# A change to a kernel

A Trainium2 kernel in raw Bass. Each change is traced through the code before it is run; then its result is given, and at the end why.

## The inputs

From the reference program:

~~~python
D_MODEL = 1024
BATCH = 1
SEQ = 256
DEPTH = 1
NSA_HEADS = 8
NSA_KV_HEADS = 2
NSA_HEAD_DIM = 64
CMP_BLOCK = 32
CMP_STRIDE = 16
CMP_HIDDEN = 256
SEL_BLOCK = 64
SEL_TOPK = 8
WINDOW = 512
Q_BLOCK = 64
FORCE_BONUS = 1e4
GLA_HEADS = 4
GLA_KEY_DIM = 64
GLA_VAL_DIM = 128
GLA_CHUNK = 64
GLA_GATE_RANK = 16
GLA_TAU = 16.0
ROPE_THETA = 500000.0
ROPE_DIM = NSA_HEAD_DIM // 4
N_EXPERTS = 32
TOP_K = 4
D_FF = 1024
SWIGLU_LIMIT = 7.0
SWIGLU_ALPHA = 1.702
EXPERT_BLOCK = 256
EPS = 1e-6
NEG_INF = -1e30
NSA_WIDTH = NSA_HEADS * NSA_HEAD_DIM
NSA_KV_WIDTH = NSA_KV_HEADS * NSA_HEAD_DIM
GLA_KEY_WIDTH = GLA_HEADS * GLA_KEY_DIM
GLA_WIDTH = GLA_HEADS * GLA_VAL_DIM
IN_SIZES = (NSA_WIDTH, NSA_KV_WIDTH, NSA_KV_WIDTH, NSA_KV_WIDTH, NSA_KV_WIDTH, NSA_KV_WIDTH, NSA_KV_WIDTH,
            NSA_HEADS * 3, GLA_KEY_WIDTH, GLA_KEY_WIDTH, GLA_WIDTH, GLA_GATE_RANK, GLA_WIDTH)
IN_WIDTH = sum(IN_SIZES)
kernel_name = 'hybrid_nsa_gla_moe_block'
~~~

The reference program's inputs, by name, type and shape:

~~~text
x: float32 [1, 256, 1024]
positions: int32 [1, 256]
norm1_g: float32 [1, 1024]
w_in: float32 [1, 1024, 2856]
nsa_q_norm_g: float32 [1, 64]
nsa_k_norm_g: float32 [1, 3, 64]
cmp_pos_k: float32 [1, 32, 64]
cmp_w1_k: float32 [1, 2048, 256]
cmp_w2_k: float32 [1, 256, 64]
cmp_pos_v: float32 [1, 32, 64]
cmp_w1_v: float32 [1, 2048, 256]
cmp_w2_v: float32 [1, 256, 64]
gla_w_gate: float32 [1, 16, 256]
gla_b_gate: float32 [1, 256]
gla_norm_g: float32 [1, 128]
w_out: float32 [1, 1024, 1024]
norm2_g: float32 [1, 1024]
w_router: float32 [1, 1024, 32]
b_router: float32 [1, 32]
w_gate_up: float32 [1, 32, 1024, 2048]
b_gate_up: float32 [1, 32, 2048]
w_down: float32 [1, 32, 1024, 1024]
b_down: float32 [1, 32, 1024]
~~~

## The kernel

This version passes the check below. Parts that the changes do not touch are left out, as marked.

~~~python
import math
import numpy as np
import concourse.bass as bass
from concourse import mybir
from contextlib import ExitStack
F32 = mybir.dt.float32
F32R = mybir.dt.float32r
I32 = mybir.dt.int32
ALU = mybir.AluOpType
ACT = mybir.ActivationFunctionType
AX = mybir.AxisListType
P = 128
S, D = 256, 1024
NT = S // P
DK = D // P
DH = 64
HKV, G = 2, 4
HQ = HKV * G
# ... lines 19 to 24 left out
E, TOPK, FF = 32, 4, 1024
CAP = 64
# ... lines 27 to 32 left out
IN_PIECES = [(0, 512), (512, 1024), (1024, 1304), (1304, 1816), (1816, 2328), (2328, 2856)]
NF = len(IN_PIECES) + 4
NSLOT = 6
SLOTW = [max([512] + [b - a for a, b in IN_PIECES[i::NSLOT]]) * DK for i in range(NSLOT)]
PIECES = 6
UP_COLS = [0, FF, 512, FF + 512]
UNITS = [(0, 1), (2, 3), (4, 5), (6,)]
NU = len(UNITS)
NV = NU - 1
SPLIT = sum(len(u) for u in UNITS)
RING = 2
PROJ = [("q", 0, 512), ("kv", 512, 512), ("w", 1024, 280), ("gqk", 1304, 512), ("gv", 1816, 512),
        ("glr", 2328, 16), ("gr", 2344, 512)]
# ... lines 46 to 52 stand in the diff
FILLER = -3e38
MAGIC = 12582912.0
TWO_PI = (6.28125, 0.0019340515136718750, 2 * math.pi - 6.28125 - 0.0019340515136718750)
PI32 = 3.1415925
def decoder_layer(nc, x, positions, norm1_g, w_in, nsa_q_norm_g, nsa_k_norm_g, cmp_pos_k, cmp_w1_k, cmp_w2_k,
                  cmp_pos_v, cmp_w1_v, cmp_w2_v, gla_w_gate, gla_b_gate, gla_norm_g, w_out, norm2_g,
                  w_router, b_router, w_gate_up, b_gate_up, w_down, b_down, out):
    ctx = ExitStack()
    with ctx:
        place = [(nc.sbuf_base + 31) // 32 * 32]
        def at(name, shape, dt, offset):
            return nc.alloc_sbuf_tensor_at(name, shape, dt, offset=offset)
# ... lines 65 to 70 left out
        ident = sb("ident", [P, P])
        ones = sb("ones", [P, P])
# ... lines 73 to 77 left out
        bias_t = sb("bias_t", [P, 2 * FF // P, E])
        rounds_f = sb("rounds_f", [P, 4])
        rounds_i = sb("rounds_i", [P, 1], I32)
        token = sb("token", [P, 4])
# ... lines 82 to 85 left out
        gu = sb("gu", [P, 2, 512])
# ... lines 87 to 89 left out
        a_hl = sb("a_hl", [P, DK, 2 * CAP], F32R)
        onehot = sb("onehot", [P, NT, CAP], F32R)
        pgr = sb("pgr", [P, NT, 2, CAP])
        pgw = sb("pgw", [P, NT, 2, CAP])
        pgt = sb("pgt", [P, S], F32R)
        gslot = sb("gslot", [P, 1])
        yh = sb("yh", [P, D], F32R)
        yl = sb("yl", [P, D], F32R)
        loop_end = place[0]
        place[0] = shared
        xr = sb("xr", [P, NT, D])
        xn_at = place[0]
        xn = sb("xn", [P, NT, D])
        xt_at = place[0]
# ... lines 104 to 117 left out
        kst_at = place[0]
# ... lines 119 to 122 left out
        pt_at = place[0]
        pt = sb("pt", [P, 2, 2 * G * P])
# ... lines 125 to 129 left out
        wrt = sb("wrt", [P, DK, E])
        brt = sb("brt", [P, E])
# ... lines 132 to 136 left out
        stri = sb("stri", [P, P])
# ... lines 138 to 157 left out
        st = sb("st", [P, 800])
        assert place[0] <= nc.sbuf_usable_end, (place[0], nc.sbuf_usable_end)
        assert loop_end <= loga_at
        g1b = at("g1b", [P, D], F32, sq_at)
        junk = at("junk", [P, D], F32, qt_at)
# ... lines 163 to 169 stand in the diff
        sgr = at("sgr", [P, NT, 512], F32, en_at)
# ... lines 171 to 177 stand in the diff
        pcs = at("pcs", [P, NT, G, DH], F32, sq_at + 4096)
        rtmp = at("rtmp", [P, 4, 12, RD // 2], F32, hid_at)
        otmp = at("otmp", [P, G * DH], F32, sq_at + 3072)
        otmp2 = at("otmp2", [P, NT, G * DH], F32, en_at)
        osum = rr[:, :, 0:HQ, :]
        go = gqk
        qd, kd, kstate = gqk[:, :, 0:256], en, es
        banks = [ctx.enter_context(nc.psum_tensor(f"bank{i}", [P, 512], F32)) for i in range(8)]
        t_bank, x_bank = banks[6], banks[7]
        st_used = [0]
        def stc(*shape):
            n = int(np.prod(shape))
            v = st[:, st_used[0]:st_used[0] + n]
            st_used[0] += n
            if len(shape) == 2:
                v = v.rearrange("p (a b) -> p a b", b=shape[1])
            if len(shape) == 3:
                v = v.rearrange("p (a b c) -> p a b c", b=shape[1], c=shape[2])
            return v
        ms_x, rs_x, nw_x = stc(NT), stc(NT), stc(NT)
        ms_r, rs_r, nw_r = stc(NT, 12), stc(NT, 12), stc(NT, 12)
# ... lines 199 to 204 stand in the diff
        lg, lgm = stc(NT, E + TOPK), stc(NT, E + TOPK)
# ... lines 206 to 219 stand in the diff
        def slot(i, width):
            return stage[i % NSLOT][:, 0:DK * width].rearrange("p (k n) -> p k n", k=DK)
        def front_slot(i):
            if i < len(IN_PIECES):
                return slot(i, IN_PIECES[i][1] - IN_PIECES[i][0])
            return slot(i, 512)
        def comp_slot(i):
            return stage[i % NSLOT][:, 0:16 * HID].rearrange("p (k n) -> p k n", k=16)
        def front_arrived(eng, i):
            eng.wait_ge(s[f"stage{i % NSLOT}"], 16 * (i // NSLOT + 1))
# ... lines 230 to 241 left out
        def front_used(eng, i):
            if i < len(IN_PIECES):
                eng.wait_ge(s["proj_full"], NT * (i + 1 + (i == len(IN_PIECES) - 1)))
            elif i < len(IN_PIECES) + 2:
                eng.wait_ge(s["h_full"], i - len(IN_PIECES) + 1)
            else:
                eng.wait_ge(s["wo_full"], NT * (i - len(IN_PIECES) - 1))
        block = ctx.enter_context(nc.Block())
        @block.sync
        def _(sp):
            for ti in range(NT):
                sp.dma_start(xr[:, ti, :], x[0, ti * P:(ti + 1) * P, :]).then_inc(s["x"], 16)
            sp.dma_start(g1b[:], norm1_g[0].partition_broadcast(P)).then_inc(s["g1"], 16)
            for i in range(NF):
# ... lines 256 to 259 left out
                if i < len(IN_PIECES):
                    src, dst = split_k(w_in[0])[:, :, IN_PIECES[i][0]:IN_PIECES[i][1]], front_slot(i)
                elif i < len(IN_PIECES) + 2:
                    src = split_k((cmp_w1_k, cmp_w1_v)[i - len(IN_PIECES)][0])
                    dst = comp_slot(i)
                else:
                    m = i - len(IN_PIECES) - 2
                    src, dst = split_k(w_out[0])[:, :, 512 * m:512 * (m + 1)], front_slot(i)
                sp.dma_start(dst, src).then_inc(s[f"stage{i % NSLOT}"], 16)
# ... lines 269 to 271 left out
            sp.wait_ge(s["rounds"], 1)
# ... lines 273 to 283 left out
        def _(pool):
# ... lines 285 to 310 left out
            for dst, src in small:
                pool.dma_start(dst, src, allow_slow_non_contiguous=True).then_inc(s["small"], 16)
# ... lines 313 to 326 left out
            step(nc.gpsimd.memset(blk[0:CH, 0:CH], 1.0))
            step(nc.gpsimd.memset(blk[CH:P, CH:P], 1.0))
            step(nc.gpsimd.memset(stri[:], 1.0))
            select(stri[:], ALU.is_gt, 0.0, 0, [[1, P]], -1)
            step(nc.gpsimd.iota(iota_i[:], [[1, CAP]], base=0, channel_multiplier=0))
# ... lines 332 to 338 stand in the diff
                ks = UNITS[-1]
                pool.wait_ge(s["wh"], it * (PIECES * NU) + (j + 1) * NU)
                nc.gpsimd.tensor_tensor(wl[:, j % RING, ks[0]:ks[-1] + 1, :], slot(NF + j, 512)[:, ks[0]:ks[-1] + 1, :],
                                        wh[:, j % RING, ks[0]:ks[-1] + 1, :].bitcast(F32), ALU.subtract)\
                    .then_inc(s["wl_pool"], 1)
            pool.wait_ge(s["rounds"], 1)
            last_step = pool.value_load(rounds_i[0:1, 0:1], min_val=E - 1, max_val=ROUNDS * E - 1)
            with pool.Fori(0, last_step + 1) as it:
                for j in range(PIECES):
                    split_low(it, j)
        @block.scalar
        def _(act):
            n_act = [0]
            def rstd(what, a, r):
                act.wait_ge(s["ms_" + what], 1)
                link(nc.scalar.activation(r, a, ACT.Ln))
                nc.scalar.activation(r, r, ACT.Exp, scale=-0.5).then_inc(s["rs_" + what], 1)
            def link(ins):
                n_act[0] += 1
                ins.then_inc(s["act"], 1)
                act.wait_ge(s["act"], n_act[0])
# ... lines 360 to 390 left out
            def evac_pt(i):
# ... lines 392 to 394 left out
                last.then_inc(s["pts"], 1)
            def exps(i):
                br, ti, h = GROUPS[i]
                keys = P * (ti + 1)
                act.wait_ge(s["nmax"], i + 1)
                for g in range(G):
                    v = pb[:, i % 2, g * keys:(g + 1) * keys]
                    nc.scalar.activation(v, v, ACT.Exp, bias=smax[:, i, g:g + 1], scale=SCALE,
                                         accum_out=sden[:, i, g:g + 1]).then_inc(s["pexp"], 1)
# ... lines 404 to 409 left out
            nc.scalar.activation(rope[:, 3, :, :], rope[:, 0, :, :], ACT.Sin, scale=0.5).then_inc(s["sin"], 1)
# ... lines 411 to 419 left out
            for q in range(3):
# ... lines 421 to 424 left out
                else:
                    nc.scalar.copy(kst[:], banks[4][:].rearrange("p (b t) -> p b t", b=2)).then_inc(s["qrt"], 1)
# ... lines 427 to 441 left out
            nc.scalar.copy(post[:], banks[6][:, 0:32].rearrange("p (c k) -> p c k", c=2)).then_inc(s["post"], 1)
# ... lines 443 to 445 left out
            nc.scalar.copy(glrt[0:16, :], banks[7][0:16, 0:S]).then_inc(s["glrt"], 1)
# ... lines 447 to 451 left out
            nc.scalar.activation(en[:], en[:], ACT.Ln, bias=1.0).then_inc(s["e1"], 1)
# ... lines 453 to 459 left out
            nc.scalar.activation(en[:], b, ACT.Exp, scale=-1.0).then_inc(s["bexp"], 1)
# ... lines 461 to 464 left out
            act.wait_ge(s["dec_full"], 1)
            nc.scalar.activation(dect[:], banks[7][:, 0:8].rearrange("p (h c) -> p h c", h=2), ACT.Exp)\
                .then_inc(s["dec"], 1)
            for t, b in ((qdt, banks[5]), (kdt, banks[6])):
                act.wait_ge(s["qdt_full"], 1 if t is qdt else 2)
                nc.scalar.copy(t[:], b[:].rearrange("p (h t) -> p h t", h=2)).then_inc(s["qdt"], 1)
# ... lines 471 to 477 left out
            exps(7)
            act.wait_ge(s["kct_full"], 1)
            nc.scalar.copy(kct[0:DH, :], banks[7][0:DH, 0:NCMP])
            nc.scalar.copy(kct[DH:P, :], banks[7][0:DH, HKO:NCW]).then_inc(s["kct"], 1)
            evac_pt(7)
# ... lines 483 to 513 stand in the diff
                    act.wait_ge(s["unit_free"], it * (PIECES * NU) + j * NU + q + 1)
                    nc.scalar.copy(wh[:, j % RING, ks[0]:ks[-1] + 1, :], slot(NF + j, 512)[:, ks[0]:ks[-1] + 1, :])\
                        .then_inc(s["wh"], 1)
            def gather_evac(fill, half):
                act.wait_ge(s["xfill"], fill)
                nc.scalar.copy(xs[:, 4 * half:4 * half + 4, :], x_bank[:].rearrange("p (k n) -> p k n", k=4))\
                    .then_inc(s["x_free"], 1)
            def up_evac(it, n):
                act.wait_ge(s["block_full"], it * PIECES + n + 1)
                act.wait_ge(s["merged"], it * 4 + n + 1)
                nc.scalar.copy(gu[:, n % 2, :], banks[4 + n % 2][:]).then_inc(s["gu"], 1)
            def down_high(it, m):
                act.wait_ge(s["block_full"], it * PIECES + 5 + m)
                act.wait_ge(s["comb"], it * NT + NT)
                act.wait_ge(s["gslot"], it + 1)
                nc.scalar.activation(yh[:, 512 * m:512 * (m + 1)], banks[4 + m][:], ACT.Copy, scale=gslot[:])\
                    .then_inc(s["yh"], 1)
            def act_half(it, hf):
                act.wait_ge(s["hb"], it * 2 + hf + 1)
                nc.scalar.activation(sig[:], hb[:, 0, :, :], ACT.Sigmoid, scale=ALPHA).then_inc(s["sigm"], 1)
                act.wait_ge(s["actf"], it * 2 + hf + 1)
                nc.scalar.copy(a_hl[:, 4 * hf:4 * hf + 4, 0:CAP], actf[:]).then_inc(s["ahi"], 1)
            def body(it, last):
# ... lines 537 to 548 left out
                if not last:
                    gather_evac(it * 3 + 4, 1)
                act.wait_ge(s["xfill"], it * 3 + (3 if last else 5))
                act.wait_ge(s["yl"], it * 2 + 2)
                nc.scalar.copy(gslot[:], x_bank[:, S:S + 1]).then_inc(s["gslot"], 1)
                nc.scalar.copy(pgt[:], x_bank[:, 0:S]).then_inc(s["x_free"], 1)
                if not last:
                    split_high(it + 1, 0)
                down_high(it, 0)
# ... lines 558 to 569 stand in the diff
        @block.vector
        def _(dve):
            n_dve = [0]
            V = nc.vector
            def link(ins):
# ... lines 575 to 586 stand in the diff
                                            op0=ALU.mult, op1=ALU.add, accum_out=ms_x[:, ti:ti + 1]))
            V.tensor_scalar(ms_x, ms_x, 1.0 / D, EPS, ALU.mult, ALU.add).then_inc(s["ms_x"], 1)
            dve.wait_ge(s["ms_x"], 1)
            newton("x", ms_x, rs_x, nw_x)
            dve.wait_ge(s["g1"], 16)
            for ti in range(NT):
                V.scalar_tensor_tensor(out=xn[:, ti, :], in0=xr[:, ti, :], scalar=rs_x[:, ti:ti + 1], in1=g1b[:],
# ... lines 594 to 615 left out
            V.tensor_scalar(ms_r, ms_r, 1.0 / DH, EPS, ALU.mult, ALU.add).then_inc(s["ms_r"], 1)
# ... lines 617 to 626 left out
            for ti in range(NT):
# ... lines 628 to 636 left out
                V.tensor_tensor(lo, rtmp[:, 0], rtmp[:, 1], ALU.subtract).then_inc(s["qr_ready"], 1)
                V.tensor_tensor(hi, rtmp[:, 2], rtmp[:, 3], ALU.add).then_inc(s["qr_ready"], 1)
# ... lines 639 to 643 left out
            def soft(i):
                br, ti, h = GROUPS[i]
                keys = P * (ti + 1)
                dve.wait_ge(s["sc_full"], i + 1)
                mask = cmask[:, 2 * P - keys:2 * P] if ti == 0 else cmask[:]
                per = 512 // keys
                for b in range(G // per):
                    V.tensor_tensor(pb[:, i % 2, b * 512:b * 512 + 512].rearrange("p (g k) -> p g k", g=per),
                                    banks[b][:].rearrange("p (g k) -> p g k", g=per),
                                    mask.unsqueeze(1).to_broadcast([P, per, keys]), ALU.add).then_inc(s["soft"], 1)
# ... lines 654 to 656 left out
                V.tensor_scalar(smax[:, i, :], smax[:, i, :], -SCALE, None, ALU.mult).then_inc(s["nmax"], 1)
            def gather_out(i):
                br, ti, h = GROUPS[i]
                dve.wait_ge(s["pexp"], G * (i + 1))
# ... lines 661 to 665 left out
                if br == 0:
                    V.tensor_tensor(o, pv, bc(scoef[:, i, :], DH), ALU.mult).then_inc(s["pv_read"], 1)
                else:
                    tmp = otmp[:].rearrange("p (g d) -> p g d", g=G)
                    V.tensor_tensor(tmp, pv, bc(scoef[:, i, :], DH), ALU.mult).then_inc(s["pv_read"], 1)
                    dve.wait_ge(s["pv_read"], i + 1)
# ... lines 672 to 680 left out
            for c in range(2):
                V.memset(tb[:, c, :, NCMP:HKO], 0.0)
                for h in range(HKV):
                    steps_of = kx[:, c, h, :].rearrange("p (n k) -> p k n", k=8)
                    for half in range(2):
                        k8 = slice(8 * half, 8 * half + 8)
                        V.tensor_tensor(tb[:, c, k8, h * HKO:h * HKO + NCMP], steps_of[:, :, half:half + NCMP],
                                        bc(post[:, c, k8], NCMP), ALU.add).then_inc(s["tb"], 1)
# ... lines 689 to 713 left out
            for par in range(2):
                dve.wait_ge(s["at_full"], par + 1)
                V.tensor_tensor(ats[:, par].rearrange("p t h n -> p (t h) n"),
                                banks[5 + par][:].rearrange("p (a n) -> p a n", a=4),
                                tri[:].unsqueeze(1).to_broadcast([P, 4, P]), ALU.mult).then_inc(s["ats"], 1)
            dve.wait_ge(s["kc_full"], 1)
            link(V.tensor_copy(kcn[:], banks[7][0:NCW, 0:DH]))
            V.tensor_copy(vcs[:], banks[7][0:NCW, DH:2 * DH]).then_inc(s["kcn"], 1)
            link(V.tensor_tensor(kcq[:], kcn[:], kcn[:], ALU.mult))
            link(V.reduce_sum(ms_k[0:NCW, :], kcq[:], AX.X))
            V.tensor_scalar(ms_k[0:NCW, :], ms_k[0:NCW, :], 1.0 / DH, EPS, ALU.mult, ALU.add).then_inc(s["ms_k"], 1)
# ... lines 725 to 749 left out
            for ti in range(NT):
                for par in range(2):
                    dve.wait_ge(s["o_full"], 2 * ti + par + 1)
                    V.tensor_copy(go[:, ti, :].rearrange("p (h r d) -> p h r d", h=2, r=2)[:, :, par, :],
                                  banks[O_BANKS[ti][par]][:, 0:2 * DV].rearrange("p (h d) -> p h d", h=2))\
                        .then_inc(s["go"], 1)
            dve.wait_ge(s["go"], 2 * NT)
            link(V.tensor_tensor(gsq[:], go[:], go[:], ALU.mult))
            link(V.tensor_reduce(ms_g, gsq[:].rearrange("p t (h d) -> p t h d", h=GH), AX.X, ALU.add))
            V.tensor_scalar(ms_g, ms_g, 1.0 / DV, EPS, ALU.mult, ALU.add).then_inc(s["ms_g"], 1)
# ... lines 760 to 764 left out
            V.tensor_tensor(go[:], go[:], gr[:], ALU.mult).then_inc(s["glaout"], 1)
# ... lines 766 to 781 left out
            for h in range(HKV):
# ... lines 783 to 785 left out
                for ti in range(NT):
                    last = V.tensor_tensor(v[:, ti], v[:, ti],
                                           mc01[:, ti, :].unsqueeze(1).to_broadcast([P, G, NCMP]), ALU.mult)
                last.then_inc(s["pc"], 1)
                dve.wait_ge(s["pc"], h + 1)
                link(V.tensor_reduce(cd, v, AX.X, ALU.add))
            link(V.tensor_scalar(cden, cden, 0.5, None, ALU.max))
            link(V.reciprocal(cden, cden))
            link(V.tensor_tensor(cden, cden, gates[:, :, :, 0], ALU.mult))
            for h in range(HKV):
                dve.wait_ge(s["oc_full"], h + 1)
                if h:
# ... lines 798 to 835 stand in the diff
            V.tensor_tensor(lgr, lg[:, :, 0:E], bc(ntop, E), ALU.add).then_inc(s["ntop"], 1)
            link(V.memset(top[:, :, TOPK:8], FILLER))
            for ti in range(NT):
                link(V.match_replace(lgm[:, ti, :], top[:, ti, :], lg[:, ti, :], -FILLER))
            V.tensor_tensor(msk, lgm[:, :, 0:E], lg[:, :, 0:E], ALU.not_equal).then_inc(s["msk"], 1)
            dve.wait_ge(s["msk"], 1)
            dve.wait_ge(s["gexp"], 1)
            link(V.tensor_tensor(gate, gate, msk, ALU.mult))
            link(V.tensor_reduce(gsum, gate, AX.X, ALU.add))
            link(V.reciprocal(gsum, gsum))
            V.tensor_tensor(gate, gate, bc(gsum, E), ALU.mult).then_inc(s["gate"], 1)
            dve.wait_ge(s["gate"], 1)
# ... lines 848 to 860 stand in the diff
            V.tensor_scalar(rounds_i[:], rounds_f[:, 0:1], float(E - 1), None, ALU.add).then_inc(s["rounds"], 1)
            def split_low(it, j):
                for q, ks in enumerate(UNITS[:NV]):
                    dve.wait_ge(s["wh"], it * (PIECES * NU) + j * NU + q + 1)
                    V.tensor_tensor(wl[:, j % RING, ks[0]:ks[-1] + 1, :], slot(NF + j, 512)[:, ks[0]:ks[-1] + 1, :],
                                    wh[:, j % RING, ks[0]:ks[-1] + 1, :].bitcast(F32), ALU.subtract)\
                        .then_inc(s["wl"], 1)
            def down_low(it, m):
                dve.wait_ge(s["yh"], it * 2 + m + 1)
                V.scalar_tensor_tensor(out=yl[:, 512 * m:512 * (m + 1)], in0=banks[4 + m][:], scalar=gslot[:],
                                       in1=yh[:, 512 * m:512 * (m + 1)].bitcast(F32),
                                       op0=ALU.mult, op1=ALU.subtract).then_inc(s["yl"], 1)
# ... lines 873 to 881 left out
            def swiglu(it, hf):
                dve.wait_ge(s["merged"], it * 4 + 2 * hf + 4)
                bias = bias_t[:].rearrange("p (a b c) e -> p b a c e", a=2, b=2)[:, hf, :, :, bass.ds(it % E, 1)]
                V.tensor_tensor(hb[:], t_bank[:].rearrange("p (a c n) -> p a c n", a=2, c=4),
                                bias.to_broadcast([P, 2, 4, CAP]), ALU.add).then_inc(s["t_free"], 1)
                dve.wait_ge(s["t_free"], it * 2 + hf + 2)
                V.tensor_scalar(hb[:, 0], hb[:, 0], LIMIT, None, ALU.min).then_inc(s["hb"], 1)
                V.tensor_scalar(hb[:, 1], hb[:, 1], LIMIT, -LIMIT, ALU.min, ALU.max).then_inc(s["loopdve"], 1)
                dve.wait_ge(s["hb"], it * 2 + hf + 1)
                dve.wait_ge(s["loopdve"], it * 4 + 2 * hf + 1)
                V.scalar_tensor_tensor(out=hb[:, 1], in0=hb[:, 1], scalar=1.0, in1=hb[:, 0],
                                       op0=ALU.add, op1=ALU.mult).then_inc(s["loopdve"], 1)
                dve.wait_ge(s["loopdve"], it * 4 + 2 * hf + 2)
# ... lines 895 to 897 left out
                V.tensor_tensor(a_hl[:, 4 * hf:4 * hf + 4, CAP:], actf[:],
                                a_hl[:, 4 * hf:4 * hf + 4, 0:CAP].bitcast(F32), ALU.subtract).then_inc(s["a_hl"], 1)
            def one_hot(it):
                V.tensor_tensor(onehot[:], slots_of(1), place_of(posm, it, 1), ALU.is_equal).then_inc(s["onehot"], 1)
            def body(it, last):
# ... lines 903 to 905 left out
                V.tensor_tensor(pgr[:], slots_of(2), place_of(posm, it, 1, 1), ALU.is_equal).then_inc(s["pgr"], 1)
                dve.wait_ge(s["pgr"], it + 1)
                V.tensor_tensor(pgw[:], pgr[:], place_of(gates4, it, 1, 1), ALU.mult).then_inc(s["pgw"], 1)
                split_low(it, 2)
                split_low(it, 3)
                swiglu(it, 0)
                split_low(it, 4)
                swiglu(it, 1)
                split_low(it, 5)
                if not last:
                    split_low(it + 1, 0)
                down_low(it, 0)
# ... lines 918 to 938 stand in the diff
            for ti in range(NT):
                dve.wait_ge(s["comb"], last_step * NT + NT + ti + 1)
                for m in range(2):
                    V.tensor_copy(yout[:, ti, 512 * m:512 * (m + 1)], banks[2 * ti + m][:]).then_inc(s["yout"], 1)
        @block.tensor
        def _(pe):
            mm, tp = nc.tensor.matmul, nc.tensor.transpose
# ... lines 946 to 979 left out
            def scores(i):
                br, ti, h = GROUPS[i]
                keys = P * (ti + 1)
                if i:
                    pe.wait_ge(s["nmax"], i)
# ... lines 985 to 989 left out
                last.then_inc(s["sc_full"], 1)
            def values(i):
                br, ti, h = GROUPS[i]
                n = ti + 1
                if i:
                    pe.wait_ge(s["pts"], i)
                for g in range(G):
                    pe.wait_ge(s["pexp"], G * i + g + 1)
# ... lines 998 to 1002 left out
                if i:
                    pe.wait_ge(s["pv_read"], i)
                pe.wait_ge(s["pts"], i + 1)
# ... lines 1006 to 1079 left out
            last.then_inc(s["dec_full"], 1)
# ... lines 1081 to 1107 left out
            last.then_inc(s["kc_full"], 1)
# ... lines 1109 to 1111 left out
            tp(banks[7][0:DH, 0:NCW], kcn[:], ident[0:NCW, 0:NCW]).then_inc(s["kct_full"], 1)
# ... lines 1113 to 1125 left out
            for ti in range(NT):
                for par in range(2):
                    pe.wait_ge(s["ats"], par + 1)
                    b = banks[O_BANKS[ti][par]]
                    if ti and par:
                        pe.wait_ge(s["go"], 1)
                    for hp in range(2):
# ... lines 1133 to 1135 left out
                        for j in range(2):
                            ci = 2 * ti + j
                            if ci:
                                last = mm(b[64 * j:64 * j + 64, hp * DV:(hp + 1) * DV],
                                          qdt[par * 64:par * 64 + 64, hp, ti * P + 64 * j:ti * P + 64 * j + 64],
                                          sta[par * 64:par * 64 + 64, hp, ci - 1, :], start=False, stop=True,
                                          skip_group_check=True)
                    last.then_inc(s["o_full"], 1)
            pe.wait_ge(s["kct"], 1)
            for h in range(HKV):
                pe.wait_ge(s["go"], h + 2)
                for ti in range(NT):
                    for g in range(G):
                        last = mm(banks[6 + h][:, ti * 64 + g * NCMP:ti * 64 + (g + 1) * NCMP],
# ... lines 1150 to 1226 stand in the diff
                for c in range(4):
                    k = 4 * half + c
                    for hl in range(2):
                        for ti in range(NT):
                            last = mm(x_bank[:, c * P + hl * CAP:c * P + (hl + 1) * CAP],
                                      h2s[:, ti, hl, k * P:(k + 1) * P], onehot[:, ti, :],
                                      start=ti == 0, stop=ti == NT - 1)
                last.then_inc(s["xfill"], 1)
            def block_products(it, j, lhs, first=0, end=NU):
# ... lines 1236 to 1238 left out
                elif j < 2:
                    pe.wait_ge(s["yl"], it * 2 + j + 1)
                else:
                    pe.wait_ge(s["gu"], it * 4 + j - 1)
                pe.wait_ge(s[f"stage{expert_slot(j)}"], it * 16 + 16 * (front_loads(j) + 1))
                w = slot(NF + j, 512)
                for q, ks in list(enumerate(UNITS))[first:end]:
                    if lhs is a_hl and q in (0, 2):
                        pe.wait_ge(s["a_hl"], it * 2 + 1 + q // 2)
# ... lines 1248 to 1254 left out
                    last.then_inc(s["unit_free"], 1)
# ... lines 1256 to 1260 left out
            def merge(it, n):
                pe.wait_ge(s["gu"], it * 4 + n + 1)
                if n % 2 == 0:
                    pe.wait_ge(s["t_free"], it * 2 + n // 2 + 1)
# ... lines 1265 to 1268 left out
            def combine(it, ti):
                pe.wait_ge(s["yl"], it * 2 + 2)
# ... lines 1271 to 1275 left out
            def slots(it, fill):
                pe.wait_ge(s["x_free"], fill)
                pe.wait_ge(s["pgw"], it + 1)
# ... lines 1279 to 1284 left out
            def body(it, last):
# ... lines 1286 to 1296 left out
                merge(it, 3)
                combine(it, 1)
                block_products(it, 4, a_hl, 0, 2)
                if not last:
                    gather(it * 3 + 4, it + 2, 1)
# ... lines 1302 to 1310 stand in the diff
            pe.wait_ge(s["x_free"], last_step * 3 + 3)
            body(last_step, True)
            for ti in range(NT):
                combine(last_step + 1, ti)
def kernel(x, positions, norm1_g, w_in, nsa_q_norm_g, nsa_k_norm_g, cmp_pos_k, cmp_w1_k, cmp_w2_k,
           cmp_pos_v, cmp_w1_v, cmp_w2_v, gla_w_gate, gla_b_gate, gla_norm_g, w_out, norm2_g,
           w_router, b_router, w_gate_up, b_gate_up, w_down, b_down):
# ... lines 1318 to 1334 left out
~~~

## The check

Each version is built for the chip and then run in the instruction-level simulator with its race detector on. The run must end, and the outputs must be finite and agree with the reference within bounds. A version can fail by a data race, a semaphore race, a deadlock, NaN or inf, wrong values, a read of memory that it has not written, or a refusal by the build. The simulator fills memory that was never written with NaN and refuses most reads of bytes that still belong to an earlier tile.

## Change 1, to the kernel above

~~~diff
--- before.py
+++ after.py
@@ -46,7 +46,6 @@
 GROUPS = [(br, ti, h) for br in range(2) for ti in range(NT) for h in range(HKV)]
 PROJ_BANKS = [4, 5, 6, 7, 4, 5, 6, 7, 5, 6, 7, 5, 6, 7]
 PT_BANKS = (2, 3)
-WO_BANKS = (0, 1, 2, 3)
 O_BANKS = [(5, 6), (7, 5)]
 N_SMALL = 14
 N_CONST = 20
@@ -163,7 +162,8 @@
         kx = at("kx", [P, 2, HKV, P], F32, xt_at)
         tb = at("tb", [P, 2, 16, NCW], F32, xt_at + 2048)
         g2b = at("g2b", [P, D], F32, xt_at)
-        bdn = at("bdn", [E, D], F32, xt_at + 4096)
+        sqx = xr
+        bdn = at("bdn", [E, D], F32, kst_at)
         pb = at("pb", [P, 2, G * S], F32, xn_at)
         ot = at("ot", [P, DK, S], F32, xn_at)
         sta = at("sta", [P, 2, 3, DV], F32, sq_at)
@@ -171,7 +171,7 @@
         gsq = at("gsq", [P, NT, 512], F32, loga_at)
         brow = at("brow", [E, 2 * FF], F32, pt_at)
         h2t = at("h2t", [P, DK, S], F32, qt_at)
-        gtt = at("gtt", [E, S], F32, kst_at)
+        gtt = at("gtt", [E, S], F32, pt_at)
         h2 = at("h2", [P, NT, D], F32, gv_at)
         h2s = at("h2s", [P, NT, 2, D], F32R, loga_at)
         yout = at("yout", [P, NT, D], F32, loga_at)
@@ -199,6 +199,7 @@
         ms_k, rs_k, nw_k = stc(1), stc(1), stc(1)
         ms_g, rs_g, nw_g = stc(NT, GH), stc(NT, GH), stc(NT, GH)
         ms_y, rs_y, nw_y = stc(NT), stc(NT), stc(NT)
+        ms2 = stc(NT, 2)
         gsig = stc(NT, 24)
         cmax, cden = stc(NT, HQ), stc(NT, HQ)
         smax, sden, scoef = stc(8, G), stc(8, G), stc(8, G)
@@ -206,14 +207,14 @@
         top, msk, gate, lgr = stc(NT, 8), stc(NT, E), stc(NT, E), stc(NT, E)
         gsum, ntop, cnts = stc(NT), stc(NT), stc(E)
         s = {n: ctx.enter_context(nc.semaphore("s_" + n)) for n in (
-            "oc_read dec_full "
+            "oc_read dec_full sqy rs_fine bdn "
             "proj_full h_full wo_full x g1 rounds block_full wl wl_pool yout out const hid g2 pv_full brow small act rope "
             "sin xt_full xt proj kx_full kx post_full post qt_full qt glrt_full glrt z_full absz e1 qr_full qrt "
             "sigh b_full bexp dec esd es ht_full hidt qdt_full qdt kct_full kct u_full sgr csub cexp pct_full pct "
             "pt_full pts nmax pexp ot_full ot h2 h2hi h2t_full h2t bias_full bias ntop gexp gt_full gtt unit_free "
             "wh xfill x_free merged gu comb hb yh yl sigm actf ahi dve ms_x xn ms_r rn tb qr_ready loga qd "
             "kc_full kcn ms_k at_full ats sta o_full go ms_g glaout cs_full csc pc oc_full osum_c sc_full soft "
-            "pv_read osum x1 ms_y h2s rt_full msk gate pos_full t_free loopdve a_hl onehot pgr pgw gslot yinit rs_x rs_r "
+            "pv_read osum ms_y h2s rt_full msk gate pos_full t_free loopdve a_hl onehot pgr pgw gslot rs_x rs_r "
             "rs_k rs_g rs_y stage0 stage1 stage2 stage3 stage4 stage5 ").split()}
         def split_k(w):
             return w.rearrange("(k p) n -> p k n", p=P)
@@ -332,7 +333,9 @@
             assert c[0] == N_CONST, c[0]
             pool.wait_ge(s["hid"], 2)
             pool.dma_start(g2b[:], norm2_g[0].partition_broadcast(P)).then_inc(s["g2"], 16)
-            pool.dma_start(bdn[:], b_down[0]).then_inc(s["g2"], 16)
+            pool.wait_ge(s["sc_full"], 8)
+            pool.wait_ge(s["kc_full"], 1)
+            pool.dma_start(bdn[:], b_down[0]).then_inc(s["bdn"], 16)
             pool.wait_ge(s["oc_full"], 2)
             pool.dma_start(brow[:], b_gate_up[0]).then_inc(s["brow"], 16)
             def split_low(it, j):
@@ -483,31 +486,50 @@
             act.wait_ge(s["u_full"], 3)
             nc.scalar.activation(sgr[:], gr[:], ACT.Sigmoid).then_inc(s["sgr"], 1)
             rstd("g", ms_g, rs_g)
+            for q in range(2):
+                act.wait_ge(s["ot_full"], q + 1)
+                nc.scalar.copy(ot[:, 4 + 2 * q:6 + 2 * q, :], banks[4 + q][:].rearrange("p (k t) -> p k t", k=2))\
+                    .then_inc(s["ot"], 1)
             act.wait_ge(s["csub"], 1)
             for h in range(HKV):
                 v = pcs[:, :, :, h * HKO:h * HKO + NCMP]
                 nc.scalar.activation(v, v, ACT.Exp, scale=SCALE).then_inc(s["cexp"], 1)
             for ti in range(NT):
                 act.wait_ge(s["pct_full"], ti + 1)
-                nc.scalar.copy(pt[0:DH, 0, ti * 512:(ti + 1) * 512], banks[PT_BANKS[ti]][0:DH, :]).then_inc(s["pct"], 1)
-            for q in range(4):
-                act.wait_ge(s["ot_full"], q + 1)
-                nc.scalar.copy(ot[:, 2 * q:2 * q + 2, :], banks[4 + q][:].rearrange("p (k t) -> p k t", k=2))\
+                nc.scalar.copy(pt[0:DH, 0, ti * 512:(ti + 1) * 512], banks[6 + ti][0:DH, :]).then_inc(s["pct"], 1)
+            for q in range(2):
+                act.wait_ge(s["ot_full"], q + 3)
+                nc.scalar.copy(ot[:, 2 * q:2 * q + 2, :], banks[6 + q][:].rearrange("p (k t) -> p k t", k=2))\
                     .then_inc(s["ot"], 1)
+            def square(q):
+                m, ti = q // 2, q % 2
+                act.wait_ge(s["wo_full"], q + 1)
+                nc.scalar.activation(sqx[:, ti, 512 * m:512 * (m + 1)], banks[2 * ti + m][:], ACT.Square,
+                                     accum_out=ms2[:, ti, m:m + 1]).then_inc(s["sqy"], 1)
+            def h2t_evac(q):
+                m, ti = q // 2, q % 2
+                act.wait_ge(s["h2t_full"], q + 1)
+                nc.scalar.copy(h2t[:, 4 * m:4 * m + 4, ti * P:(ti + 1) * P],
+                               banks[4 + q][:].rearrange("p (k t) -> p k t", k=4)).then_inc(s["h2t"], 1)
+            square(0)
+            square(1)
+            h2t_evac(0)
+            square(2)
+            h2t_evac(1)
+            square(3)
+            h2t_evac(2)
             rstd("y", ms_y, rs_y)
-            for ti in range(NT):
-                act.wait_ge(s["h2"], ti + 1)
-                nc.scalar.copy(h2s[:, ti, 0, :], h2[:, ti, :]).then_inc(s["h2hi"], 1)
-            for q in range(4):
-                act.wait_ge(s["h2t_full"], q + 1)
-                nc.scalar.copy(h2t[:, 2 * q:2 * q + 2, :], banks[4 + q][:].rearrange("p (k t) -> p k t", k=2))\
-                    .then_inc(s["h2t"], 1)
-            act.wait_ge(s["bias_full"], 1)
-            nc.scalar.copy(bias_t[:], banks[0][:].rearrange("p (k e) -> p k e", e=E)).then_inc(s["bias"], 1)
+            h2t_evac(3)
+            act.wait_ge(s["rs_fine"], 1)
+            for ti in range(NT):
+                nc.scalar.activation(h2s[:, ti, 0, :], h2[:, ti, :], ACT.Copy, scale=rs_y[:, ti:ti + 1])\
+                    .then_inc(s["h2hi"], 1)
             act.wait_ge(s["ntop"], 1)
             nc.scalar.activation(gate, lgr, ACT.Exp).then_inc(s["gexp"], 1)
+            act.wait_ge(s["bias_full"], 1)
+            nc.scalar.copy(bias_t[:], banks[4][:].rearrange("p (k e) -> p k e", e=E)).then_inc(s["bias"], 1)
             act.wait_ge(s["gt_full"], 1)
-            nc.scalar.copy(gtt[:], banks[4][0:E, 0:S]).then_inc(s["gtt"], 1)
+            nc.scalar.copy(gtt[:], banks[5][0:E, 256:256 + S]).then_inc(s["gtt"], 1)
             def split_high(it, j):
                 act.wait_ge(s[f"stage{expert_slot(j)}"], it * 16 + 16 * (front_loads(j) + 1))
                 for q, ks in enumerate(UNITS):
@@ -558,12 +580,12 @@
                 if not last:
                     split_high(it + 1, 1)
                 down_high(it, 1)
+            split_high(0, 0)
+            gather_evac(1, 0)
+            gather_evac(2, 1)
+            split_high(0, 1)
             act.wait_ge(s["rounds"], 1)
             last_step = act.value_load(rounds_i[0:1, 0:1], min_val=E - 1, max_val=ROUNDS * E - 1)
-            gather_evac(1, 0)
-            gather_evac(2, 1)
-            split_high(0, 0)
-            split_high(0, 1)
             with act.Fori(0, last_step) as it:
                 body(it, False)
             body(last_step, True)
@@ -575,12 +597,16 @@
                 n_dve[0] += 1
                 ins.then_inc(s["dve"], 1)
                 dve.wait_ge(s["dve"], n_dve[0])
-            def newton(what, a, r, w):
+            def newton(what, a, r, w, done=None):
                 dve.wait_ge(s["rs_" + what], 1)
                 link(V.tensor_tensor(w, r, r, ALU.mult))
                 link(V.tensor_tensor(w, w, a, ALU.mult))
                 link(V.tensor_scalar(w, w, -0.5, 1.5, ALU.mult, ALU.add))
-                link(V.tensor_tensor(r, r, w, ALU.mult))
+                if done is None:
+                    link(V.tensor_tensor(r, r, w, ALU.mult))
+                else:
+                    V.tensor_tensor(r, r, w, ALU.mult).then_inc(done, 1)
+                    dve.wait_ge(done, 1)
             dve.wait_ge(s["x"], 16 * NT)
             for ti in range(NT):
                 link(V.tensor_tensor_reduce(out=junk[:], in0=xr[:, ti, :], in1=xr[:, ti, :], scale=1.0, scalar=0.0,
@@ -798,38 +824,31 @@
                     dve.wait_ge(s["osum_c"], NT * h)
                 for ti in range(NT):
                     V.tensor_tensor(otmp2[:, ti].rearrange("p (g d) -> p g d", g=G),
-                                    banks[h][:, ti * 256:(ti + 1) * 256].rearrange("p (g d) -> p g d", g=G),
+                                    banks[4 + h][:, ti * 256:(ti + 1) * 256].rearrange("p (g d) -> p g d", g=G),
                                     bc(cden[:, ti, h * G:(h + 1) * G], DH), ALU.mult).then_inc(s["oc_read"], 1)
                 dve.wait_ge(s["oc_read"], NT * (h + 1))
                 for ti in range(NT):
                     o = osum[:, ti, h * G:(h + 1) * G, :]
                     V.tensor_tensor(o, o, otmp2[:, ti].rearrange("p (g d) -> p g d", g=G), ALU.add)\
                         .then_inc(s["osum_c"], 1)
+            dve.wait_ge(s["g2"], 16)
             for q in range(4):
                 m, ti = q // 2, q % 2
-                dve.wait_ge(s["wo_full"], q + 1)
-                xv = xr[:, ti, 512 * m:512 * (m + 1)]
-                V.tensor_tensor(xv, xv, banks[WO_BANKS[q]][:], ALU.add).then_inc(s["x1"], 1)
-            dve.wait_ge(s["x1"], 4)
-            for ti in range(NT):
-                link(V.tensor_tensor_reduce(out=junk[:], in0=xr[:, ti, :], in1=xr[:, ti, :], scale=1.0, scalar=0.0,
-                                            op0=ALU.mult, op1=ALU.add, accum_out=ms_y[:, ti:ti + 1]))
+                dve.wait_ge(s["sqy"], q + 1)
+                cols = slice(512 * m, 512 * (m + 1))
+                V.tensor_tensor(h2[:, ti, cols], banks[2 * ti + m][:], g2b[:, cols], ALU.mult).then_inc(s["h2"], 1)
+            link(V.tensor_tensor(ms_y, ms2[:, :, 0], ms2[:, :, 1], ALU.add))
             V.tensor_scalar(ms_y, ms_y, 1.0 / D, EPS, ALU.mult, ALU.add).then_inc(s["ms_y"], 1)
             dve.wait_ge(s["ms_y"], 1)
-            newton("y", ms_y, rs_y, nw_y)
-            dve.wait_ge(s["g2"], 32)
-            for ti in range(NT):
-                V.scalar_tensor_tensor(out=h2[:, ti, :], in0=xr[:, ti, :], scalar=rs_y[:, ti:ti + 1], in1=g2b[:],
-                                       op0=ALU.mult, op1=ALU.mult).then_inc(s["h2"], 1)
-            dve.wait_ge(s["h2"], NT)
-            for ti in range(NT):
-                dve.wait_ge(s["h2hi"], ti + 1)
-                V.tensor_tensor(h2s[:, ti, 1, :], h2[:, ti, :], h2s[:, ti, 0, :].bitcast(F32), ALU.subtract)\
-                    .then_inc(s["h2s"], 1)
+            dve.wait_ge(s["h2"], 4)
+            V.memset(token[:, 3:4], 0.0).then_inc(s["unit_free"], RING * NU)
+            newton("y", ms_y, rs_y, nw_y, s["rs_fine"])
             dve.wait_ge(s["rt_full"], 1)
             V.memset(lg[:, :, E:], FILLER)
-            link(V.tensor_tensor(lg[:, :, 0:E], banks[3][:, 0:NT * E].rearrange("p (t e) -> p t e", t=NT),
-                                 brt[:].unsqueeze(1).to_broadcast([P, NT, E]), ALU.add))
+            for ti in range(NT):
+                last = V.scalar_tensor_tensor(out=lg[:, ti, 0:E], in0=banks[5][:, ti * E:(ti + 1) * E],
+                                              scalar=rs_y[:, ti:ti + 1], in1=brt[:], op0=ALU.mult, op1=ALU.add)
+            link(last)
             for ti in range(NT):
                 link(V.max(top[:, ti, :], lg[:, ti, 0:E]))
             link(V.tensor_scalar(ntop, top[:, :, 0], -1.0, None, ALU.mult))
@@ -848,13 +867,18 @@
             V.memset(gates4[:, :, ROUNDS * E:], 0.0)
             for r in range(ROUNDS):
                 V.tensor_copy(gates4[:, :, r * E:(r + 1) * E], gate)
+            for ti in range(NT):
+                dve.wait_ge(s["h2hi"], ti + 1)
+                V.scalar_tensor_tensor(out=h2s[:, ti, 1, :], in0=h2[:, ti, :], scalar=rs_y[:, ti:ti + 1],
+                                       in1=h2s[:, ti, 0, :].bitcast(F32), op0=ALU.mult, op1=ALU.subtract)\
+                    .then_inc(s["h2s"], 1)
             dve.wait_ge(s["pos_full"], 1)
             V.memset(posm[:, :, ROUNDS * E:], -1.0)
-            link(V.scalar_tensor_tensor(out=lgr, in0=banks[1][:, 0:NT * E].rearrange("p (t e) -> p t e", t=NT),
+            link(V.scalar_tensor_tensor(out=lgr, in0=banks[6][:, 0:NT * E].rearrange("p (t e) -> p t e", t=NT),
                                         scalar=1.0, in1=msk, op0=ALU.add, op1=ALU.mult))
             for r in range(ROUNDS):
                 link(V.tensor_scalar(posm[:, :, r * E:(r + 1) * E], lgr, -1.0 - CAP * r, None, ALU.add))
-            link(V.reduce_max(rounds_f[:, 0:1], banks[2][:, 0:E], AX.X))
+            link(V.reduce_max(rounds_f[:, 0:1], banks[7][:, 0:E], AX.X))
             for r in range(1, ROUNDS):
                 link(V.tensor_scalar(rounds_f[:, r:r + 1], rounds_f[:, 0:1], float(CAP * r), float(E), ALU.is_gt, ALU.mult))
             link(V.reduce_sum(rounds_f[:, 0:1], rounds_f[:, 1:ROUNDS], AX.X))
@@ -918,21 +942,20 @@
                 if not last:
                     split_low(it + 1, 1)
                 down_low(it, 1)
-            dve.wait_ge(s["yinit"], 4)
             dve.wait_ge(s["bias"], 1)
-            link(V.memset(gu[:], 0.0))
-            V.tensor_copy(pgt[:], gu[:, 0, 0:S])
-            V.tensor_copy(yh[:], gu[:].rearrange("p a n -> p (a n)"))
-            V.tensor_copy(yl[:], gu[:].rearrange("p a n -> p (a n)")).then_inc(s["yl"], 2)
+            one_hot(0)
+            V.memset(token[:, 2:3], 0.0).then_inc(s["x_free"], 1)
             V.memset(token[:, 0:1], 0.0).then_inc(s["merged"], 2)
             V.memset(token[:, 1:2], 0.0).then_inc(s["t_free"], 1)
-            V.memset(token[:, 2:3], 0.0).then_inc(s["x_free"], 1)
-            V.memset(token[:, 3:4], 0.0).then_inc(s["unit_free"], RING * NU)
-            one_hot(0)
+            dve.wait_ge(s["h2s"], NT)
+            split_low(0, 0)
+            V.tensor_scalar(pgt[:], ones[:].unsqueeze(1).to_broadcast([P, NT, P]), 0.0, None, ALU.mult)
+            V.tensor_scalar(yh[:], ones[:].unsqueeze(1).to_broadcast([P, DK, P]), 0.0, None, ALU.mult)
+            V.tensor_scalar(yl[:], ones[:].unsqueeze(1).to_broadcast([P, DK, P]), 0.0, None, ALU.mult)\
+                .then_inc(s["yl"], 2)
+            split_low(0, 1)
             dve.wait_ge(s["rounds"], 1)
             last_step = dve.value_load(rounds_i[0:1, 0:1], min_val=E - 1, max_val=ROUNDS * E - 1)
-            split_low(0, 0)
-            split_low(0, 1)
             with dve.Fori(0, last_step) as it:
                 body(it, False)
             body(last_step, True)
@@ -1150,77 +1173,94 @@
                                   qt[h * DH:(h + 1) * DH, g, ti * P:(ti + 1) * P], kct[h * DH:(h + 1) * DH, :],
                                   start=True, stop=True)
                 last.then_inc(s["cs_full"], 1)
+            pe.wait_ge(s["nmax"], 8)
+            pe.wait_ge(s["pts"], 8)
+            for ti in range(NT):
+                for m in range(2):
+                    mm(banks[2 * ti + m][:], ident[:], xr[:, ti, 512 * m:512 * (m + 1)], start=True, stop=True)
+            def to_project(q, count):
+                for kk in range(2):
+                    for ti in range(NT):
+                        k = 2 * q + kk
+                        src = osum[:, ti, 2 * k:2 * k + 2, :] if k < 4 else go[:, ti, (k - 4) * P:(k - 3) * P]
+                        last = tp(banks[4 + count][:, kk * S + ti * P:kk * S + (ti + 1) * P], src, ident[:])
+                last.then_inc(s["ot_full"], 1)
+            def project_out(q, first, end):
+                m, ti = q // 2, q % 2
+                i = len(IN_PIECES) + 2 + m
+                front_arrived(pe, i)
+                for k in range(first, end):
+                    last = mm(banks[2 * ti + m][:], ot[:, k, ti * P:(ti + 1) * P], front_slot(i)[:, k, :],
+                              start=False, stop=True, skip_group_check=True)
+                if first == 0:
+                    last.then_inc(s["wo_full"], 1)
+            pe.wait_ge(s["glaout"], 1)
+            pe.wait_ge(s["pv_read"], 8)
+            to_project(2, 0)
+            to_project(3, 1)
+            pe.wait_ge(s["ot"], 2)
+            project_out(0, 4, DK)
             pe.wait_ge(s["pc"], 2)
-            pe.wait_ge(s["pts"], 8)
             for ti in range(NT):
                 for g in range(G):
-                    last = tp(banks[PT_BANKS[ti]][0:DH, g * P:(g + 1) * P], pcs[:, ti, g, :], ident[:])
+                    last = tp(banks[6 + ti][0:DH, g * P:(g + 1) * P], pcs[:, ti, g, :], ident[:])
                 last.then_inc(s["pct_full"], 1)
+            project_out(1, 4, DK)
             pe.wait_ge(s["pct"], 2)
             for h in range(HKV):
                 for ti in range(NT):
                     for g in range(G):
                         o = ti * 512 + g * P
-                        last = mm(banks[h][:, ti * 256 + g * DH:ti * 256 + (g + 1) * DH],
+                        last = mm(banks[4 + h][:, ti * 256 + g * DH:ti * 256 + (g + 1) * DH],
                                   pt[h * HKO:h * HKO + NCMP, 0, o:o + P], vcs[h * HKO:h * HKO + NCMP, :],
                                   start=True, stop=True)
                 last.then_inc(s["oc_full"], 1)
-            pe.wait_ge(s["glaout"], 1)
+            project_out(2, 4, DK)
+            project_out(3, 4, DK)
             pe.wait_ge(s["osum_c"], 4)
-            for q in range(4):
-                for kk in range(2):
-                    for ti in range(NT):
-                        k = 2 * q + kk
-                        src = osum[:, ti, 2 * k:2 * k + 2, :] if k < 4 else go[:, ti, (k - 4) * P:(k - 3) * P]
-                        last = tp(banks[4 + q][:, kk * S + ti * P:kk * S + (ti + 1) * P], src, ident[:])
-                last.then_inc(s["ot_full"], 1)
+            to_project(0, 2)
+            to_project(1, 3)
             pe.wait_ge(s["ot"], 4)
-            for q in range(4):
+            def h2_transposed(q):
                 m, ti = q // 2, q % 2
-                i = len(IN_PIECES) + 2 + m
-                front_arrived(pe, i)
+                pe.wait_ge(s["h2"], q + 1)
+                for c in range(4):
+                    last = tp(banks[4 + q][:, c * P:(c + 1) * P], h2[:, ti, 512 * m + c * P:512 * m + (c + 1) * P],
+                              ident[:])
+                last.then_inc(s["h2t_full"], 1)
+            project_out(0, 0, 4)
+            project_out(1, 0, 4)
+            h2_transposed(0)
+            project_out(2, 0, 4)
+            h2_transposed(1)
+            project_out(3, 0, 4)
+            h2_transposed(2)
+            pe.wait_ge(s["brow"], 16)
+            pe.wait_ge(s["h2t"], 1)
+            for k in range(2 * FF // P):
+                last = tp(banks[4][:, k * E:(k + 1) * E], brow[:, k * P:(k + 1) * P], ident[0:E, 0:E])
+            last.then_inc(s["bias_full"], 1)
+            h2_transposed(3)
+            for ti in range(NT):
+                pe.wait_ge(s["h2t"], 3 + ti)
                 for k in range(DK):
-                    last = mm(banks[WO_BANKS[q]][:], ot[:, k, ti * P:(ti + 1) * P], front_slot(i)[:, k, :],
-                              start=k == 0, stop=k == DK - 1)
-                last.then_inc(s["wo_full"], 1)
-            pe.wait_ge(s["brow"], 16)
-            pe.wait_ge(s["x1"], 4)
-            for k in range(2 * FF // P):
-                last = tp(banks[0][:, k * E:(k + 1) * E], brow[:, k * P:(k + 1) * P], ident[0:E, 0:E])
-            last.then_inc(s["bias_full"], 1)
-            pe.wait_ge(s["h2"], NT)
-            for q in range(4):
-                for kk in range(2):
-                    for ti in range(NT):
-                        k = 2 * q + kk
-                        last = tp(banks[4 + q][:, kk * S + ti * P:kk * S + (ti + 1) * P], h2[:, ti, k * P:(k + 1) * P], ident[:])
-                last.then_inc(s["h2t_full"], 1)
-            pe.wait_ge(s["h2t"], 4)
-            for ti in range(NT):
-                for k in range(DK):
-                    last = mm(banks[3][:, ti * E:(ti + 1) * E], h2t[:, k, ti * P:(ti + 1) * P], wrt[:, k, :],
+                    last = mm(banks[5][:, ti * E:(ti + 1) * E], h2t[:, k, ti * P:(ti + 1) * P], wrt[:, k, :],
                               start=k == 0, stop=k == DK - 1)
             last.then_inc(s["rt_full"], 1)
             pe.wait_ge(s["msk"], 1)
-            mm(banks[1][:, 0:E], stri[:], msk[:, 0, :], start=True, stop=True)
-            mm(banks[1][:, E:2 * E], stri[:], msk[:, 1, :], start=True, stop=False)
-            mm(banks[1][:, E:2 * E], ones[:], msk[:, 0, :], start=False, stop=True)
-            mm(banks[2][:, 0:E], ones[:], msk[:, 0, :], start=True, stop=False)
-            mm(banks[2][:, 0:E], ones[:], msk[:, 1, :], start=False, stop=True).then_inc(s["pos_full"], 1)
+            mm(banks[6][:, 0:E], stri[:], msk[:, 0, :], start=True, stop=True)
+            mm(banks[6][:, E:2 * E], stri[:], msk[:, 1, :], start=True, stop=False)
+            mm(banks[6][:, E:2 * E], ones[:], msk[:, 0, :], start=False, stop=True)
+            mm(banks[7][:, 0:E], ones[:], msk[:, 0, :], start=True, stop=False)
+            mm(banks[7][:, 0:E], ones[:], msk[:, 1, :], start=False, stop=True).then_inc(s["pos_full"], 1)
             pe.wait_ge(s["gate"], 1)
             for ti in range(NT):
-                last = tp(banks[4][0:E, ti * P:(ti + 1) * P], gate[:, ti, :], ident[:])
+                last = tp(banks[5][0:E, 256 + ti * P:256 + (ti + 1) * P], gate[:, ti, :], ident[:])
             last.then_inc(s["gt_full"], 1)
-            pe.wait_ge(s["gtt"], 1)
-            pe.wait_ge(s["g2"], 32)
-            pe.wait_ge(s["rounds"], 1)
-            pe.wait_ge(s["bias"], 1)
-            for ti in range(NT):
+            def gated_bias(ti):
                 for m in range(2):
-                    b = banks[2 * ti + m][:]
-                    mm(b, ident[:], xr[:, ti, 512 * m:512 * (m + 1)], start=True, stop=False)
-                    mm(b, gtt[:, ti * P:(ti + 1) * P], bdn[:, 512 * m:512 * (m + 1)], start=False, stop=True)\
-                        .then_inc(s["yinit"], 1)
+                    mm(banks[2 * ti + m][:], gtt[:, ti * P:(ti + 1) * P], bdn[:, 512 * m:512 * (m + 1)],
+                       start=False, stop=True, skip_group_check=True)
             def gather(fill, hots, half):
                 pe.wait_ge(s["x_free"], fill)
                 pe.wait_ge(s["onehot"], hots)
@@ -1302,9 +1342,17 @@
                 block_products(it, 4, a_hl, 2)
                 slots(it, it * 3 + (3 if last else 5))
                 block_products(it, 5, a_hl)
+            pe.wait_ge(s["gtt"], 1)
+            pe.wait_ge(s["bdn"], 16)
+            pe.wait_ge(s["h2"], 4)
+            pe.wait_ge(s["sqy"], 4)
+            gated_bias(0)
+            pe.wait_ge(s["rounds"], 1)
             last_step = pe.value_load(rounds_i[0:1, 0:1], min_val=E - 1, max_val=ROUNDS * E - 1)
             gather(1, 1, 0)
+            gated_bias(1)
             gather(2, 1, 1)
+            pe.wait_ge(s["bias"], 1)
             with pe.Fori(0, last_step) as it:
                 pe.wait_ge(s["x_free"], it * 3 + 3)
                 body(it, False)
~~~

### Trace

1. The hunks in order.
- WO_BANKS is removed.
- `sqx = xr`. `bdn` moves to `kst_at` (4096 B) and `gtt` to `pt_at` (1024 B).
- `ms2` is new. Semaphores `sqy`, `rs_fine`, `bdn` are added; `x1`, `yinit` are dropped.
- Pool: `bdn` load waits `sc_full` 8 and `kc_full` 1.
- ACT: `ot` copies split 2+2, pct from banks 6/7, `square`, `h2t_evac`, scaled `h2s` high part, bias from bank 4, gtt from bank 5, `split_high` before `rounds`.
- DVE: `newton` gets `done`; oc read from banks 4/5; `h2` is unscaled; logits are scaled by `rs_y`; `h2s` low part comes later; tokens move; zero fills come from `ones`.
- PE: residual preloaded in banks 0-3, projection in halves, `h2_transposed`, router in bank 5, positions in 6/7, `gated_bias`.

2. Preload of banks 0-3. Do scores or pt transposes still live there? Group scores with 256 keys fill banks 0 and 1 (`banks[b]`, G//per = 2). `nmax` 8 follows DVE's last read, and `pts` 8 follows ACT's copies of banks 2 and 3. Both waits precede `mm(banks[2 * ti + m][:], ident[:], xr..., start=True`. The Trainium skill's PSUM page says `first_mm` sets the bits of the written columns, and later matmuls without it add. All 512 columns are written, so every `start=False` in `project_out` and `gated_bias` adds.

3. Early transposes. `to_project(2, 0)` writes bank 4 and `to_project(3, 1)` bank 5, k = 4..7. Is bank 5 free? O_BANKS used it for (0,0) and (1,1); DVE reads both before `glaout`, which PE awaits. `pv_read` 8 covers the values' output bank, whose name is in lines left out. ACT copies to `ot[:, 4:8]`, bytes 4096..8191 of `xn_at`, which is `pb[:, 1]`. The last pb reads were PE transposes before `pts` 8, and ACT acts after `ot_full`, later on the PE queue. Ordered.

4. The pct and oc chain. cs results sit in banks 6/7; `pc` 2 follows their read by DVE and ACT's exp of pcs. Transposes then write banks 6/7, `pct` 2 frees them. oc goes to banks 4/5, freed by `ot` 2. DVE reads `banks[4 + h]` after `oc_full`. `osum_c` 4 then releases `to_project(0, 2)` and `(1, 3)` into banks 6 and 7, copied to `ot[:, 0:2]` and `ot[:, 2:4]`. Indices match k = 0..3.

5. Is there a cycle here? ACT now awaits `ot_full` 1 and 2 before `csub`. PE reaches those after `cs_full`, needing `glaout`, which DVE issues before the cs subtraction, and `pv_read` 8. ACT has issued `exps(7)` and `evac_pt(7)` already, so `pv_read` 8 needs nothing later from ACT. The printed lines show no cycle.

6. Projection. q = 0: m 0, ti 0, bank 0; q = 1: bank 2; q = 2: bank 1; q = 3: bank 3. `wo_full` rises only with `first == 0`, after k = 0..3, and k = 4..7 precede it on the same queue. The tensor engine page says matmuls complete in program order, so the count covers both halves. `front_used` for i = 8 needs 2 and for i = 9 needs 4; both come after all reads of that slot.

7. `square` overwrites xr. Who still reads xr? Only the preload, ahead of `wo_full` on PE. The old bias-init read of xr is gone. ACT reads the bank, increments `sqy`, and only then does DVE read the same bank, so the two never collide. PE writes it next in `gated_bias`, after `h2` 4 and `sqy` 4.

8. `h2_transposed(q)` writes banks 4..7: 4/5 released by `osum_c` 4, 6/7 by `ot` 4. `h2t_evac(q)` stores columns k = 4m..4m+3 of ti, four 128-wide blocks; shapes agree. Bias transposes take all 512 columns of bank 4 after `h2t` 1. Router ti = 0 needs q 0 and 2: `h2t` 3; ti = 1 needs all: 4. ACT order is square 0, 1, evac 0, square 2, evac 1, square 3, evac 2, rstd, evac 3; PE gives wo 1, wo 2, h2t 1, wo 3, h2t 2, wo 4, h2t 3, bias, h2t 4. No wait points backwards. DVE's h2 step q needs `sqy` q+1 and g2 16 only.

9. Normalisation. `ms_y` is ms2 summed over m, linked, then scaled with EPS. h2 carries x·g2; logits become bank·rs_y + brt, and h2s = h2·rs_y with low = h2·rs_y − high. Algebra unchanged. `rs_fine` is waited by DVE itself and by ACT before reading `rs_y`. The st tile: the visible stc calls total about 680 of 800, so four more fit.

10. Bank 5 columns: router 0..63, gt 256..511. DVE's read precedes `gate`, which PE awaits. Banks 6/7 for positions: evac 2 and 3 were awaited. DVE reads them before `rounds`, and PE awaits `rounds` before `gather` writes bank 7; bank 6 needs the `t_free` token, issued after that read.

11. gtt over brow at `pt_at`: ACT copies gtt after waiting `bias_full`, so brow's readers have finished. brow itself loads after `oc_full` 2, when pt is dead; pt and brow are both 8192 B.

12. bdn at `kst_at`: kst is read by scores up to `sc_full` 8. The next bytes are lines left out; `kc_full` suggests compression operands. Whether 4096 B reaches pt or h2t is unseen.

13. Removed `yinit` wait: do DVE's onehot, pgt, yh, yl writes hit bytes PE still reads? Loop buffers overlay the front region from `shared`. gu 4096, a_hl 4096, onehot 512, pgr 1024, pgw 1024, pgt 1024, yh and yl 4096 each come to nearly 20 KiB; unseen small ones add a few. xr, xn, xt take 24 KiB. xr, ot and g2b are dead by then. The placement of wh and wl is unseen.

14. Start of loop. `unit_free` gets 8 early; waits for j 0 and 1 need 1..8. ACT's `split_high(0, 0)` needs only stage data; DVE's `rounds` does not depend on it. gather reads h2s, whose low part is written on DVE, after its wait for ACT's `h2hi`, before the linked steps leading to `rounds`, which PE awaits. The zero fills increment `yl` by 2, completing after pgt and yh in FIFO order. Their input is [P, 8, 128] against [P, 1024], with equal element counts; the skill states no rank rule.

15. Weighing. No fault follows from printed lines. The riskiest access is PE's read of bdn and gtt while DVE writes onehot, pgt, yh and yl, held apart by placement at `kst_at` and `pt_at`. The riskiest ordered one is the overwrite of xr, closed by `act.wait_ge(s["wo_full"], q + 1)`. A pass is forecast, with residual risk in the hidden layout and the zero-fill shapes.

Verdict before the run: it passes the check (chance of passing: 77 in 100).

### Result

The version passed the check.

## Why change 1 passed

A near version failed with a data race:

~~~text
PsumBankConflict: PSUM bank conflict (core 0): Activation READ(bank0) and the earlier DVE READ(bank0) both use PSUM bank 0, partitions 0-31, and nothing orders them: the earlier instruction is DVE instruction #195 and engine Activation is only synchronized with DVE instructions through #194.
Prior Instruction I-1330 : DVE TensorTensor wait:S[s_wo_full]>=1 out=[dt.float32@h2_144_set:[[2048, 128], [1, 512]]] in=[dt.float32@bank0_set:[[512, 128], [1, 512]], dt.float32@g2b_134_set:[[1024, 128], [1, 512]]] op=AluOpType.mult  update:S[s_h2]++1
[cut]
~~~

From that version to this one:

~~~diff
--- before.py
+++ after.py
@@ -835,8 +835,7 @@
             for q in range(4):
                 m, ti = q // 2, q % 2
-                dve.wait_ge(s["wo_full"], q + 1)
+                dve.wait_ge(s["sqy"], q + 1)
                 cols = slice(512 * m, 512 * (m + 1))
                 V.tensor_tensor(h2[:, ti, cols], banks[2 * ti + m][:], g2b[:, cols], ALU.mult).then_inc(s["h2"], 1)
-            dve.wait_ge(s["sqy"], 4)
             link(V.tensor_tensor(ms_y, ms2[:, :, 0], ms2[:, :, 1], ALU.add))
             V.tensor_scalar(ms_y, ms_y, 1.0 / D, EPS, ALU.mult, ALU.add).then_inc(s["ms_y"], 1)
~~~

The easiest place to break is the new double reading of banks 0 to 3. ScalarE squares each bank: `act.wait_ge(s["wo_full"], q + 1)`, then an `ACT.Square` on `banks[2 * ti + m]` that increments `sqy`. VectorE multiplies the same bank by `g2b`. Its `dve.wait_ge(s["sqy"], q + 1)` starts that read only once ScalarE's read has completed.

In the near version VectorE waited for `wo_full` instead, so both engines were released by the same increment. The message names the pair: the DVE TensorTensor I-1330, waiting `S[s_wo_full]>=1` and reading bank0, and an Activation READ of bank0. Activation was synchronized with DVE only through #194, and the read is #195. The later `dve.wait_ge(s["sqy"], 4)` came after those reads and ordered nothing between them.

The deciding rule is in the message and in the Trainium skill's PSUM page: two engines on one bank and quadrant collide, read against read included, with wrong data and status 1004 measured on trn2. The kernel before the change had only VectorE read these projection results.

The wait transfers the order from PE too: `sqy` q+1 follows `wo_full` q+1. The banks for q = 0..3 are 0, 2, 1, 3, so ScalarE may square the next bank while VectorE reads the previous one.

The trace in hindsight. Step 7 decided it: "ACT reads the bank, increments `sqy`, and only then does DVE read the same bank". That is exactly the order the near version lacked.

Two phrases in step 14 are false. The first is that `split_high(0, 0)` "needs only stage data". It also waits for `unit_free`, 1 to 4 for j = 0, which the same step shows to be met by the token of 8. The second is that the zero fills' input is [P, 8, 128] against [P, 1024]: that holds for `yh` and `yl`, but the fill of `pgt` reads `[P, NT, P]`, which is [P, 2, 128], against [P, 256]. The element counts agree there too, so both conclusions stand.

Recounted: the printed `stc` calls come to 675, and 679 with `ms2`, of 800. The buffers listed in step 13 come to 19968 bytes.

Steps 3, 5, 12 and 13 rested partly on left-out lines: the values' output bank, the order before `csub`, the bytes at `kst_at`, and the loop buffers' layout. The pass settles these, and the zero-fill shapes, for the build and the simulator only.

To carry over. When a change lets a second engine read a PSUM bank that one engine read before, check that one reader waits for the other's completion; a shared wait on the matmul's semaphore does not order two readers.
